# A change to a kernel

A Trainium2 kernel in raw Bass. Each change is traced through the code before it is run; then its result is given, and at the end why.

## The inputs

From the reference program:

~~~python
D_MODEL = 1024
BATCH = 1
SEQ = 256
DEPTH = 2
HEAD_DIM = 64
HEADS_A = 8
VDIM_A = 2 * HEAD_DIM
WIDTH_A = HEADS_A * VDIM_A
DILATED_GROUPS = ((128, 1), (512, 4), (2048, 16))
N_GROUPS_B = 3
HEADS_PER_GROUP_B = 4
HEADS_B = N_GROUPS_B * HEADS_PER_GROUP_B
WIDTH_B = HEADS_PER_GROUP_B * HEAD_DIM
D_FF = 4 * D_MODEL
ROPE_THETA = 500000.0
ROT_FRACTION = 4
Q_BLOCK = 128
EPS = 1e-6
NEG_INF = -1e30
Q_A_COLS = HEADS_A * 2 * HEAD_DIM
K_A_COLS = HEADS_A * 2 * HEAD_DIM
V_A_COLS = HEADS_A * VDIM_A
QKV_B_COLS = HEADS_B * HEAD_DIM
GATE_COLS = 2 * D_MODEL
IN_COLS = Q_A_COLS + K_A_COLS + V_A_COLS + 3 * QKV_B_COLS + GATE_COLS
IN_SPLITS = (
    Q_A_COLS,
    Q_A_COLS + K_A_COLS,
    Q_A_COLS + K_A_COLS + V_A_COLS,
    Q_A_COLS + K_A_COLS + V_A_COLS + QKV_B_COLS,
    Q_A_COLS + K_A_COLS + V_A_COLS + 2 * QKV_B_COLS,
    Q_A_COLS + K_A_COLS + V_A_COLS + 3 * QKV_B_COLS,
)
DEPTH_2 = 1
CTX_LEN = 256
GRID_W = 64
HY_WIDTH = 512
HY_BANDS = 16
def setup_inputs(seed=0):
    out = dict(first_inputs(seed))
    for name, value in second_inputs(seed + 1).items():
        if name != "x":
            out[name + "_2"] = value
    return out
def setup_inputs(seed=0):
    import zlib
    import numpy as np
    out = dict(_drawn_inputs(seed))
    spreads = {}
    factors = {'norm_mix_g': 6.361,
     'qk_gain_a': 8.0,
     'lambda_a': 5.119,
     'subln_g_a': 4.854,
     'qk_gain_b': 8.0,
     'gate_bias': 8.0,
     'norm2_post_2': 4.232,
     'hy_conv_b_2': 33.172,
     'hy_ffn_b1_2': 24.168,
     'hy_ffn_b2_2': 30.2,
     'hy_freq_2': 64.0,
     'rw_w_up_2': 2.823,
     'rw_ln_g_2': 50.43,
     'rw_ln_b_2': 200.0,
     'norm1_pre_2': 3.863,
     'norm1_post_2': 6.365,
     'hy_ffn_w1_2': 8.0,
     'hy_ffn_w2_2': 8.0,
     'hy_ffn_w3_2': 8.0,
     'rw_a0_2': 4.477,
     'rw_r_k_2': 2.817,
     'rw_k_k_2': 3.422}
    for name, (base, spread) in spreads.items():
        noise = np.random.default_rng([zlib.crc32(name.encode()), seed]).standard_normal(out[name].shape)
        drawn = base * np.exp(spread * noise) if base else spread * noise
        out[name] = jnp.asarray(drawn.astype(out[name].dtype))
    for name, factor in factors.items():
        out[name] = (out[name] * factor).astype(out[name].dtype)
    return out
~~~

## The kernel

This version passes the check below. Parts that the changes do not touch are left out, as marked.

~~~python
from contextlib import ExitStack
import numpy as np
import concourse.bass as bass
from concourse import mybir
F32 = mybir.dt.float32
I32 = mybir.dt.int32
ALU = mybir.AluOpType
ACT = mybir.ActivationFunctionType
AX = mybir.AxisListType
P = 128
D = 1024
KT = D // P
SEQ = 256
# ... lines 14 to 21 left out
HY_W = 512
# ... lines 23 to 25 left out
N_EXP = 16
D_EXP = 2048
CAP = 32
CT = 4
# ... lines 30 to 41 left out
def vector_columns():
    cols, at = {}, 0
    def add(name, n):
        nonlocal at
        cols[name] = (at, n)
        at += n
# ... lines 48 to 51 left out
    for name, n in (("c", 8), ("c_lat", 8), ("c_ctx", 8), ("mod_b", 48), ("norm1_pre", 8), ("norm1_post", 8),
                    ("norm2_pre", 8), ("norm2_post", 8), ("conv_w0", 12), ("conv_w1", 12), ("conv_w2", 12),
                    ("conv_b", 12), ("hy_bias", 4), ("mu0", 14), ("mu1", 14), ("w0", 8), ("a0", 8), ("k_k", 4),
# ... lines 55 to 59 left out
C_IDENT, C_MEAN64, C_MEAN1024, C_MEAN128, C_ROT = 0, 128, 256, 384, 512
C_UP, C_LOW, C_UPI, C_LOWI, C_ONES, C_OFF = 640, 768, 896, 1024, 1152, 1280
C_LATE = C_UP
C_EIGHTS, C_PICK, C_UNIT = C_OFF + 3 * 128, C_OFF + 4 * 128, C_OFF + 5 * 128
# ... lines 64 to 69 stand in the diff
    c[:, C_IDENT:C_IDENT + P] = np.eye(P)
    c[:, C_MEAN64:C_MEAN64 + P] = (i[:, None] // 64 == i[None] // 64) / 64.0
    c[:, C_MEAN1024:C_MEAN1024 + P] = 1.0 / 1024
    c[:, C_MEAN128:C_MEAN128 + P] = 1.0 / 128
    for base in (0, 64):
        for d in range(8):
            c[base + d + 8, C_ROT + base + d] = -1.0
            c[base + d, C_ROT + base + d + 8] = 1.0
# ... lines 78 to 90 left out
    for qt in range(TT):
        gap = np.abs(qt * P + i[:, None] - k[None])
        for g, dil in enumerate((1, 4, 16)):
            ok = (gap % dil == 0) & (gap <= 64 * dil)
            at = C_MASKB + qt * 768 + g * SEQ
            c[:, at:at + SEQ] = np.where(ok, 0.0, NEG)
    return c
def solve_constants():
# ... lines 99 to 105 stand in the diff
    return np.concatenate([(f(a) * (f(1) - s) + f(b) * s).astype(f), np.array([b], f)]).astype(f)
def hyena_constants():
    n = 2 * SEQ
    t = np.arange(SEQ)
    def rows(time, keep):
# ... lines 111 to 113 left out
        return np.concatenate([re, im], 1) * keep[:, None]
    fwd = np.concatenate([rows(t, np.ones(SEQ)), rows(n - t, (t > 0) * 1.0)], 0)
# ... lines 116 to 118 left out
    inv = np.concatenate([re, im], 0)
    t32 = linspace32(0, 1, SEQ)
    deltas = np.abs(linspace32(np.log(1e-2) / 1.5, np.log(1e-2) / 0.3, HY_W))
    window = np.exp(-(t32[:, None] * deltas[None]).astype(np.float64))
    bands = linspace32(1e-4, 15, 16)
    arg = ((bands[None] * (np.float32(2 * np.pi / SEQ) * np.arange(SEQ, dtype=np.float32))[:, None])
           .astype(np.float32).astype(np.float64))
    feat = np.concatenate([t32[:, None], np.cos(arg), -np.sin(arg)], 1).T
# ... lines 127 to 147 left out
    def cols(name, array, l, c0, c1, rows=D, step=512):
# ... lines 149 to 189 left out
def tiled_weights(arrays):
    tiled = {}
    for key, name, l, r0, rows, c0, w in weight_chunks():
        if name is None:
            continue
# ... lines 195 to 203 left out
def rwkv_steps():
    yield "rw", 4
    yield "rw", 5
    yield "lora", 0
    yield "rw", 6
    yield "rw", 7
    yield "scan", 0
    yield "centre", 0
    yield "mix", "ctx", 4
    yield "mix", "ctx", 6
# ... lines 214 to 229 stand in the diff
        if new:
# ... lines 231 to 238 stand in the diff
            yield "S0", q, 0
            yield "BK", q, 0
# ... lines 241 to 246 left out
        if new:
            yield "spread", g, 0
# ... lines 249 to 253 left out
        if new:
            yield "spread", g, 1
        if old:
            yield "U0", q, 1
        if old:
            yield "U", q, 1
# ... lines 260 to 265 stand in the diff
            if q >= 2:
                yield "Y", q, 1
# ... lines 268 to 272 left out
        if n == 2:
            yield "kraw", 1
        yield "AK", g, 0
        yield "AK", g, 1
        for lev in range(3, 6):
            for tile in range(4):
# ... lines 279 to 284 stand in the diff
                    yield "mix", "lat", 10
            if n == 2:
                if lev == 3:
# ... lines 288 to 295 stand in the diff
            elif ahead:
                yield ("exp", "km", "mul")[lev - 3], n
            if g >= 2 and lev in (3, 4):
                yield ("RB" if lev == 3 else "RK"), g, 0
# ... lines 300 to 309 stand in the diff
            yield "XT6", g, ci
    yield "S0", 3, 0
# ... lines 312 to 328 left out
class Jobs:
    def __init__(self):
        self.order, self.at, self.count, self.last_job_of_chunk = [], {}, {"v": 0, "s": 0}, {}
        self.row, self.before = {}, []
        add = self.add
# ... lines 334 to 403 left out
    def add(self, key, engine, chunks=()):
        n = len(self.order)
        self.at[key] = (n, engine, self.count[engine])
        self.count[engine] += 1
        self.order.append(key)
        for c in chunks:
            self.last_job_of_chunk[c] = n
# ... lines 411 to 416 left out
        self.before = now
# ... lines 418 to 432 left out
    def second_block(self):
        add = self.add
        add(("fH", 0), "s")
        add(("norm", "lat", 0), "s")
# ... lines 437 to 450 left out
        for ct in range(CT):
            add(("iy", ct), "v")
        for what, g, *at in rwkv_steps():
            if what == "vt":
# ... lines 455 to 465 stand in the diff
                    add((what, g, *at, par), "v")
            elif what == "U0":
# ... lines 468 to 472 left out
            elif what == "rw":
# ... lines 474 to 483 left out
            elif what in ("spread", "widen"):
# ... lines 485 to 503 left out
        for half in range(2):
# ... lines 505 to 540 left out
A_QK, A_VA, A_VB, A_GATES, A_OA, A_OB, A_WORK = 0, 7168, 9216, 10752, 14848, 16896, 17920
# ... lines 542 to 546 left out
R_ZL, R_ZC, R_LORA, R_GUP, R_RAWC, R_RAW = 0, 3584, 5888, 6912, 17664, 19986
R_RAWR, R_Y, R_KMS = 22566, 3584, 4608
R_KK, R_VT, R_A, R_LD, R_C, R_SET, R_BKT, R_U = 7424, 8448, 10496, 11520, 12544, 13568, 21760, 23808
R_SQ, R_ROOT, R_YOUT = 13568, 14592, 19200
E_GATES, E_MIX, E_G, E_MX, E_WORK, E_ROUTER, E_SLOTS, E_SL, E_AFF = 10496, 4096, 6144, 7424, 9472, 11776, 11904, 11936, 12448
# ... lines 552 to 554 left out
def build(nc, t, out):
# ... lines 556 to 570 left out
        earlier = [m for m in range(max(0, n - EXPERT_SLOTS - 2), n) if slot_of(m) == slot_of(n)]
        return earlier[-1] if earlier else None
    with ExitStack() as ctx:
        def sb(name, shape, dt=F32):
            return ctx.enter_context(nc.sbuf_tensor(name, shape, dt))
        def sem(name):
            return ctx.enter_context(nc.semaphore(name))
# ... lines 578 to 581 left out
        cst = sb("cst", [P, NCONST])
# ... lines 583 to 591 left out
        bank = [ctx.enter_context(nc.psum_tensor(f"bank{n}", [P, 512], F32)) for n in range(BANKS)]
        def ar(at, *shape, parts=slice(0, P)):
            n = int(np.prod(shape))
            v = arena[parts, at:at + n]
            if len(shape) == 1:
                return v
            names = " ".join(f"d{i}" for i in range(len(shape)))
            return v.rearrange(f"p ({names}) -> p {names}", **{f"d{i}": s for i, s in enumerate(shape) if i})
# ... lines 600 to 603 left out
        def const(at, n=P):
            return cst[:, at:at + n]
        eps = col("eps")
        stack = cols_of("stack")
        ident, mean64, mean1024 = const(C_IDENT), const(C_MEAN64), const(C_MEAN1024)
# ... lines 609 to 617 left out
        def wide(v, n):
# ... lines 619 to 622 left out
        bank_full = sem("bank_full")
# ... lines 624 to 647 left out
        lora_loaded, router_loaded = sem("lora_loaded"), sem("router_loaded")
        pads_zeroed, conv_done = sem("pads_zeroed"), sem("conv_done")
        filter_angle, filter_sin, abs_ready = sem("filter_angle"), sem("filter_sin"), sem("abs_ready")
# ... lines 651 to 656 stand in the diff
        bonus_in, y_done, y_squared, gate_in, yrw_ready = (sem("bonus_in"), sem("y_done"), sem("y_squared"),
                                                           sem("gate_in"), sem("yrw_ready"))
        x_mid = sem("x_mid")
# ... lines 660 to 664 left out
        def filled(eng, key, turns=0):
            n = jobs.at[key][0]
            eng.wait_ge(bank_full, n + 1 + turns * EXPERT_JOBS)
            return bank[n % BANKS]
        def emptied(eng, key, turns=0):
            _, e, k = jobs.at[key]
            eng.wait_ge(freed[e], k + 1 + turns * EXPERT_EMPTIED[e])
# ... lines 672 to 689 left out
        def slot_view(key):
            n = chunk_at[key]
            _, _, _, _, rows, _, w = chunks[n]
# ... lines 693 to 702 left out
        def chunk_source(n):
            key, name, l, _, rows, c0, w = chunks[n]
# ... lines 705 to 707 left out
        def slot_rows(key):
            n = chunk_at[key]
            _, _, _, _, rows, _, w = chunks[n]
# ... lines 711 to 714 left out
        def group(g):
            return SEQS[g // 2], g % 2
# ... lines 717 to 719 left out
        def mixed_tile(s, name):
            at = {"r": 0, "k": 4, "v": 8, "lora": 12, "lg": 13}[name]
            return (R_ZL + SEQ * at) if s == "lat" else (R_ZC + SEQ * (at - 4))
# ... lines 723 to 729 left out
        def held(k, at, n=512):
# ... lines 731 to 759 left out
        picked, solved, term = (rope[:, 0, 0:P], rope[:, 0, P:2 * P], rope[:, 1, 0:P])
# ... lines 761 to 766 left out
        block = ctx.enter_context(nc.Block())
        def second_pool(pool, chain):
            g = nc.gpsimd
            def g_add(to, other):
                return nc.gpsimd.tensor_tensor(to, to, other, ALU.add)
# ... lines 772 to 778 stand in the diff
            pool.dma_start(ar(B_W2, 64, parts=slice(0, 64)), t["ffn_w2"]).then_inc(filter_loaded, 16)
            pool.dma_start(ar(B_W3, 1024, parts=slice(0, 64)), t["ffn_w3"]).then_inc(filter_loaded, 16)
            pool.dma_start(ar(B_FEAT, SEQ, parts=slice(0, 33)), t["feat"]).then_inc(filter_loaded, 16)
# ... lines 782 to 785 left out
            lora = ar(R_LORA, 2, HY_W)
            pool.dma_start(lora[0:64], t["lora_w"].rearrange("d p n -> p d n")).then_inc(lora_loaded, 16)
            pool.dma_start(lora[64:128], t["lora_a"].rearrange("d p n -> p d n")).then_inc(lora_loaded, 16)
            pool.dma_start(ar(R_GUP, HY_W), t["lora_g"]).then_inc(lora_loaded, 16)
# ... lines 790 to 793 left out
            pool.wait_ge(h_ready, H_BEFORE[norm_number("lat", 0)] + 8)
# ... lines 795 to 799 left out
            for what, g, *at in rwkv_steps():
                if what != "NT":
                    continue
                for par in range(2):
                    tile = 2 * at[0] + par
                    emptied(pool, ("NT", g, at[0], par))
                    g_mask(xt_of(g, tile), mt_of(tile), rep(const(C_EIGHTS), 4)).then_inc(inverse_begun, 1)
                if at[0] == 1:
                    pool.wait_ge(inverse_begun, 4 * (g + 1))
                    for tile in range(4):
                        g_add(mt_of(tile), rep(ident, 4)).then_inc(unit_added, 1)
# ... lines 811 to 817 left out
            nc.gpsimd.tensor_tensor(ar(E_DIAG, KT, P), rep(ident, KT), wide(amp[:, 4, :], P), ALU.mult).then_inc(diag_ready, 1)
        def second_scalar(act, chain, free, norm, shifted):
            sc = nc.scalar
# ... lines 821 to 853 left out
            def gates(i):
                b = filled(act, ("gates2", i))
                free(sc.activation(ar(E_GATES + 512 * i, 512), b[:, :], ACT.Sigmoid), ("gates2", i))
            act.wait_ge(lora_mixed, 1)
            for s in SEQS:
                lw = ar(mixed_tile(s, "lora"), SEQ, parts=slice(0, 64))
                sc.activation(lw, lw, ACT.Tanh).then_inc(tanh_ready, 1)
            for what, g, *at in rwkv_steps():
                if what == "rw":
# ... lines 863 to 865 left out
                elif what == "ksq":
                    act.wait_ge(kk_raw, g + 1)
                    filled(act, ("S", 0, 1) if g else ("iy", 3))
                    sc.activation(ar(R_SQ, 1024), ar(R_KK, 1024), ACT.Square).then_inc(kk_squared, 1)
                elif what == "vt":
                    act.wait_ge(product_ready, 1)
# ... lines 872 to 886 stand in the diff
                                last = sc.activation(ar(to + SEQ * ct, SEQ), b[:, SEQ * i:SEQ * i + SEQ], ACT.Sigmoid,
                                                     bias=col(bias, 4 * d + ct))
                            free(last, (half, g, hf))
                elif what == "exp":
                    s, d = group(g)
                    act.wait_ge(decay_sums, g + 1)
                    act.wait_ge(kk_ready, g // 2 + 1)
# ... lines 894 to 896 left out
                    c, dm = ar(R_C, 1024), ar(R_LD, 1024)
                    at_in, bt_in, rt_in = ((dm, 1.0), (c, -1.0), (c, 1.0)) if d == 0 else ((c, -1.0), (dm, 1.0), (dm, -1.0))
                    sc.activation(ar(operand(g, "AT"), 1024), at_in[0], ACT.Exp, scale=at_in[1])
                    sc.activation(ar(operand(g, "BT"), 1024), bt_in[0], ACT.Exp, scale=bt_in[1])
                    if s == "lat":
                        sc.activation(ar(operand(g, "RT"), 1024), rt_in[0], ACT.Exp, scale=rt_in[1])
                    sc.activation(stat[:, 34 + 8 * d:42 + 8 * d], stat[:, 0:8], ACT.Exp).then_inc(decay_exp, 1)
                elif what == "BK":
                    for i, half in enumerate(("bT", "kT")):
# ... lines 906 to 926 left out
            lg = ar(mixed_tile("lat", "lg"), SEQ)
            sc.activation(lg, lg, ACT.Sigmoid).then_inc(gate_in, 1)
            act.wait_ge(y_done, 1)
            sc.activation(ar(R_SQ, 1024), ar(R_Y, 1024), ACT.Square).then_inc(y_squared, 1)
# ... lines 931 to 937 left out
            for i in range(4):
                b = filled(act, ("wo2", i))
                sc.activation(ar(E_WORK + 512 * i, 512), b[:, :], ACT.Square).then_inc(wo2_squared, 1)
# ... lines 941 to 943 left out
            for i in range(4):
                act.wait_ge(x_mid, i + 1)
                sc.activation(ar(E_WORK, KT, SEQ)[:, 2 * i:2 * i + 2], xT[:, 2 * i:2 * i + 2], ACT.Square).then_inc(mid_squared, 1)
# ... lines 947 to 990 left out
            def gate(k0, q, more):
                b = filled(act, ("eu", k0, q), more)
                sc.activation(ar(E_SL + 128 * q, 128), b[:, 0:128], ACT.Silu).then_inc(silu_ready, 1)
# ... lines 994 to 1007 left out
            for tt in range(TT):
                act.wait_ge(out_summed, tt + 1)
                sc.activation(stat[:, 26 + tt:27 + tt], stat[:, 24 + tt:25 + tt], ACT.Sqrt, bias=eps, scale=1.0 / D).then_inc(out_root, 1)
        def second_vector(dve, chain, free, norm):
# ... lines 1012 to 1016 left out
            for i in range(6):
# ... lines 1018 to 1029 left out
                dve.sem_inc(conv_done, 1)
# ... lines 1031 to 1036 left out
            def mix(s, tiles):
# ... lines 1038 to 1043 left out
                emptied(dve, ("rw", tiles[-1]))
# ... lines 1045 to 1069 left out
            dve.sem_inc(product_ready, 1)
            mix("ctx", [12])
            mix("lat", [12, 13])
            dve.sem_inc(lora_mixed, 1)
            y = ar(B_YHY, CT, SEQ)
            for ct in range(CT):
                b = filled(dve, ("iy", ct))
                free(v.tensor_scalar(y[:, ct], b[:, 0:SEQ], stat[:, 60 + ct:61 + ct], None, ALU.mult), ("iy", ct))
            emptied(dve, ("iy", 3))
            for ct in range(CT):
                last = v.scalar_tensor_tensor(out=y[:, ct], in0=z[:, ct], scalar=col("hy_bias", ct), in1=y[:, ct],
# ... lines 1081 to 1084 left out
            mix("lat", [0, 1, 2, 3])
            kk = ar(R_KK, CT, SEQ)
            ld, c_, a_ = ar(R_LD, 1024), ar(R_C, 1024), ar(R_A, 1024)
            for what, g, *at in rwkv_steps():
# ... lines 1089 to 1095 stand in the diff
                        last = v.tensor_scalar(kk[:, ct], k_[:, ct], col("k_k", ct), None, ALU.mult)
                    last.then_inc(kk_raw, 1)
                elif what == "mix":
                    mix(g, [at[0], at[0] + 1])
# ... lines 1100 to 1111 stand in the diff
                    for i in range(8):
                        last = v.tensor_tensor_scan(out=c_[:, i * P:(i + 1) * P], data0=const(C_ONES),
                                                    data1=ld[:, i * P:(i + 1) * P], initial=0.0, op0=ALU.mult, op1=ALU.add)
                    chain(last)
                elif what == "centre":
                    chain(v.tensor_scalar(stat[:, 0:8], rows(c_, P)[:, :, P - 1], 0.5, None, ALU.mult))
                    chain(v.tensor_tensor(rows(c_, P), rows(c_, P), wide(stat[:, 0:8], P), ALU.subtract))
                    v.tensor_tensor(ld, c_, ld, ALU.subtract).then_inc(decay_sums, 1)
                elif what == "km":
                    dve.wait_ge(decay_exp, g + 1)
                    km = ar(R_C, CT, SEQ)
                    for ct in range(CT):
                        last = v.tensor_scalar(km[:, ct], ar(R_A, CT, SEQ)[:, ct], col("k_a", ct), stat[:, 30 + ct:31 + ct],
                                               ALU.mult, ALU.add)
                    chain(last)
                    v.tensor_tensor(a_, a_, ar(R_KK, 1024), ALU.mult)
                    chain(v.tensor_tensor(km, km, ar(mixed_tile(s, "k"), CT, SEQ), ALU.mult))
                elif what == "mul":
                    at_, bt, kt_, rt = (ar(operand(g, x), 1024) for x in ("AT", "BT", "KT", "RT"))
                    v.tensor_tensor(kt_, bt, c_, ALU.mult)
                    if s == "lat":
# ... lines 1133 to 1141 left out
                elif what in ("NT", "AK", "RB", "RK"):
                    for par in range(2):
                        tile, key = 2 * at[0] + par, (what, g, *at, par)
                        to = mt_of(tile) if what == "NT" else score_of(what, tile)
# ... lines 1146 to 1150 left out
                elif what == "spread":
# ... lines 1152 to 1156 left out
                    for i, k in enumerate(order):
                        later = slice(k + 1, 8) if d == 0 else slice(0, k)
                        n = later.stop - later.start
                        part = term[:, 0:16 * n].rearrange("p (a b) -> p a b", b=n)
# ... lines 1161 to 1182 left out
                elif what == "S0":
                    cc, _ = chunk_tokens(g, at[0])
# ... lines 1185 to 1188 left out
                    v.tensor_tensor(state_in, state(d), wide(end_decay(g, cc), 64), ALU.mult).then_inc(state_scaled, 1)
                elif what == "Y":
                    _, tok = chunk_tokens(g, at[0])
                    for par in range(2):
                        part, key = slice(64 * par, 64 * par + 64), (what, g, *at, par)
# ... lines 1194 to 1200 left out
                elif what == "S":
                    cc, _ = chunk_tokens(g, at[0])
# ... lines 1203 to 1206 left out
                    v.tensor_tensor(state(d), state(d), wide(end_decay(g, cc), 64), ALU.mult).then_inc(state_done, 1)
            kms, r_, v_ = ar(R_KMS, CT, SEQ), ar(mixed_tile("lat", "r"), CT, SEQ), ar(mixed_tile("lat", "v"), CT, SEQ)
# ... lines 1209 to 1221 left out
            dve.sem_inc(y_done, 1)
# ... lines 1223 to 1229 left out
            for hf in range(2):
# ... lines 1231 to 1234 left out
                dve.sem_inc(yrw_ready, 1)
            emptied(dve, ("gates2", 7))
            for j in range(8):
# ... lines 1238 to 1244 left out
                dve.sem_inc(gated, 1)
# ... lines 1246 to 1264 left out
            v.tensor_tensor(aff, aff, wide(stat[:, 4:6], N_EXP), ALU.mult).then_inc(aff_ready, 1)
# ... lines 1266 to 1367 left out
        def second_tensor(pe, start, finish, chunk, product, four_sums, turn, columns, norm, normed, done):
# ... lines 1369 to 1384 left out
            h_of = normed("lat", 0)
# ... lines 1386 to 1390 left out
            for tt in range(TT):
                b = start(("zt", tt))
                pe.wait_ge(z_ready, 1)
                for ct in range(CT):
                    mm = turn(b[:, ct * P:(ct + 1) * P], ar(B_Z, CT, SEQ)[:, ct, tt * P:(tt + 1) * P])
# ... lines 1396 to 1404 left out
            for ct in range(CT):
                b = start(("iy", ct))
# ... lines 1407 to 1412 stand in the diff
                return [start((name, g, ci, par), par) for par in range(2)]
            def gates(i):
                w = chunk(("gates2", 0, i // 2))
                columns(("gates2", i), w, (2 * (i % 2), 2 * (i % 2) + 1), lambda k: hT[:, 0, k], KT)
            for what, g, *at in rwkv_steps():
                if what == "rw":
                    raw(g)
                    continue
                if what == "gates2":
                    gates(g)
                    continue
                if what == "mix":
                    continue
                s, d = group(g)
                ops = [ar(operand(g, x), CT, SEQ) for x in ("AT", "BT", "KT", "RT")]
                if what == "vt":
                    pe.wait_ge(value_mixed, g + 1)
                    vz = ar(mixed_tile(SEQS[g], "v"), CT, SEQ)
                    for tt in range(TT):
                        b = start(("vt", g, tt))
                        for ct in range(CT):
# ... lines 1434 to 1453 stand in the diff
                    a, c = {"NT": (ops[1], ops[0]), "AK": (ops[2], ops[0]), "RB": (ops[1], ops[3]), "RK": (ops[2], ops[3])}[what]
                    banks = paired(what, g, at[0])
                    pe.wait_ge(prep_done, g + 1)
                    for p in range(CT):
                        mms = [product(banks[par][:, p * P:(p + 1) * P], [(a[pars[par], p, tok], c[pars[par], p, tok])])
                               for par in range(2)]
                    for mm in mms:
                        finish(mm)
                elif what == "T":
                    lev, tile = at
                    b = start((what, g, *at))
                    emptied(pe, ("widen", g, tile) if lev == 2 else ("XT", g, lev, tile))
# ... lines 1466 to 1468 left out
                elif what == "W":
                    lev, tile = at
                    b = start((what, g, *at))
                    if lev == 3:
                        pe.wait_ge(unit_added, 4 * g + tile + 1)
                    emptied(pe, ("T", g, lev - 1, tile))
# ... lines 1475 to 1477 left out
                elif what == "XT":
                    lev, tile = at
                    b = start((what, g, *at))
                    emptied(pe, ("W", g, lev, tile))
# ... lines 1482 to 1484 left out
                elif what == "pick":
                    b = start((what, g))
                    for tile in range(4):
                        pe.wait_ge(inverse_begun, 4 * g + tile + 1)
                        mm = product(b[32 * tile:32 * tile + 32, 0:P], [(const(C_PICK + 32 * p, 32), xt_of(g, tile)[:, p]) for p in range(CT)])
# ... lines 1490 to 1508 stand in the diff
                    emptied(pe, ("T", g, 5, 2 * at[0] + 1))
                    for par in range(2):
# ... lines 1511 to 1515 left out
                elif what == "XT6":
                    near, far = pars if d == 0 else pars[::-1]
# ... lines 1518 to 1525 left out
                elif what == "BK":
                    _, tok = chunk_tokens(g, at[0])
# ... lines 1528 to 1531 left out
                        finish(mm)
                elif what == "U0":
# ... lines 1534 to 1539 stand in the diff
                        for i in range(2):
                            mms = []
                            for par in range(2):
                                part = pars[par]
                                a, c = ((score_of("AK", 2 * at[0] + par)[:, p], vt[:, p, part]),
                                        (ops[0][part, p, tok], state_in[part, p]))[i]
                                mms.append(nc.tensor.matmul(banks[par][:, p * 64:(p + 1) * 64], a, c, start=(i == 0), stop=(i == 1)))
                    for mm in mms:
# ... lines 1548 to 1553 stand in the diff
                        for p in range(CT):
                            o = 256 * par + 64 * p
                            mm = product(b[:, o:o + 64], [(xt_of(g, 2 * at[0] + par)[:, p], first_u[:, par, p])])
                    finish(mm)
                elif what == "Y":
                    cc, tok = chunk_tokens(g, at[0])
                    vt = ar(R_VT + 1024 * (g // 2), TT, CT, P)[:, cc]
                    banks = paired(what, g, at[0])
                    emptied(pe, ("RK", g, at[0], 1))
                    emptied(pe, ("U", g, at[0]))
                    for p in range(CT):
                        for i in range(3):
                            mms = []
                            for par in range(2):
                                part, tile = pars[par], 2 * at[0] + par
                                a, c = ((state_in[part, p], ops[3][part, p, tok]),
                                        (solved_u[:, par, p], score_of("RB", tile)[:, p]),
                                        (vt[:, p, part], score_of("RK", tile)[:, p]))[i]
                                mms.append(nc.tensor.matmul(banks[par][part, p * P:(p + 1) * P], a, c, start=(i == 0), stop=(i == 2)))
                    for mm in mms:
                        finish(mm)
                elif what == "S":
                    cc, _ = chunk_tokens(g, at[0])
                    vt = ar(R_VT + 1024 * (g // 2), TT, CT, P)[:, cc]
# ... lines 1578 to 1580 left out
                    for p in range(CT):
                        for i in range(2):
                            for par in range(2):
                                part = pars[par]
# ... lines 1585 to 1591 left out
            for hf in range(2):
                b = start(("gmean", hf))
                finish(product(b[:, :], [(mean64, ar(R_Y + 512 * hf, 512))]))
            gates(4)
            for hf in range(2):
                b = start(("gvar", hf))
                pe.wait_ge(y_squared, 1)
                finish(product(b[:, :], [(mean64, ar(R_SQ + 512 * hf, 512))]))
            gates(5)
            pe.wait_ge(gate_in, 1)
            for hf in range(2):
                b = start(("gup", hf))
                for i in range(2):
                    ct = 2 * hf + i
                    mm = product(b[:, i * SEQ:(i + 1) * SEQ], [(ar(R_GUP, HY_W)[:, ct * P:(ct + 1) * P], ar(mixed_tile("lat", "lg"), SEQ))])
# ... lines 1607 to 1611 left out
            for j in range(8):
                b = start(("branch2", j))
                product(b[:, 0:SEQ], [(wh[:, k, j * P:(j + 1) * P], ar(B_YHY, CT, SEQ)[:, k]) for k in range(CT)])
# ... lines 1615 to 1623 stand in the diff
                    mm = nc.tensor.matmul(b[:, 0:SEQ], mean1024, work[:, k], start=(k == 0), stop=(k == KT - 1))
                return mm
            for i in range(4):
# ... lines 1627 to 1642 left out
            keep_busy(b, 4)
# ... lines 1644 to 1647 left out
            banks = [start(("router", tt), tt) for tt in range(TT)]
            keep_busy(banks[0], 3)
            for k in range(KT):
                h = normed("moe", 0)(k)
                mms = [nc.tensor.matmul(banks[tt][:, 0:N_EXP], h[:, tt * P:(tt + 1) * P], ar(E_ROUTER, KT, N_EXP)[:, k],
# ... lines 1653 to 1684 left out
            def expert(k0, e, more):
# ... lines 1686 to 1743 left out
                for what, q, tt in combine_steps(k0):
# ... lines 1745 to 1750 left out
                    toks, _ = columns_of_combined(q, tt)
# ... lines 1752 to 1760 left out
        def _(sp):
            def middle_experts():
                first = chunk_at[("w1", 1, 0)]
                with sp.Fori(1, N_EXP - 1) as e:
                    for i in range(12):
# ... lines 1766 to 1768 left out
                        _, _, _, _, rows, c0, w = chunks[n]
# ... lines 1770 to 1796 left out
        def _(pool):
# ... lines 1798 to 1800 left out
            pool.dma_start(cst[:, 0:C_LATE], t["consts"][:, 0:C_LATE]).then_inc(const_loaded, 16)
            pool.dma_start(ar(A_WORK, TT, D), t["x"].rearrange("(a p) d -> p a d", p=P)).then_inc(x_loaded, 16)
            pool.wait_ge(slot_loaded[FIRST_ADA - 1], 16)
            pool.dma_start(cst[:, C_LATE:], t["consts"][:, C_LATE:]).then_inc(late_loaded, 16)
            for l in range(DEPTH):
# ... lines 1806 to 1812 left out
                for j in range(8):
                    pool.wait_ge(gated, 8 * l + j + 1)
                    mix = ar(A_QK + SEQ * j, SEQ)
                    nc.gpsimd.tensor_tensor(mix, mix, ar(A_WORK + SEQ * (j % 4), SEQ), ALU.add).then_inc(mix_ready, 1)
            second_pool(pool, chain)
        @block.scalar
        def _(act):
# ... lines 1820 to 1832 left out
            def shifted(tag, l, shift, target):
                for k in range(KT):
                    act.wait_ge(scaled_ready, SCALED_BEFORE[norm_number(tag, l)] + k + 1)
                    nc.scalar.activation(target[:, k], target[:, k], ACT.Identity, bias=shift(k)).then_inc(h_ready, 1)
# ... lines 1837 to 1855 left out
            for to, name in ((cond(0), "c"), (cond(1)[:, :, 0:16], "c_lat"), (cond(1)[:, :, 16:32], "c_ctx")):
                nc.scalar.activation(to, wide(cols_of(name), to.shape[2]), ACT.Silu).then_inc(cond_ready, 1)
# ... lines 1858 to 1962 left out
        def _(dve):
# ... lines 1964 to 1986 left out
            def modulations(now):
                for name, l, c in before:
                    key = (name, l, c)
                    to, bias = (mods[l % 2], ("ada_b", l)) if name == "ada" else (mod, "mod_b")
# ... lines 1991 to 2061 left out
            for l in range(DEPTH):
# ... lines 2063 to 2077 left out
                for i in range(14 + 3):
                    if 1 <= i <= 14:
# ... lines 2080 to 2089 left out
                        dve.sem_inc(qk_normed, 1)
# ... lines 2091 to 2175 left out
                for j in range(8):
# ... lines 2177 to 2182 left out
                    dve.sem_inc(gated, 1)
# ... lines 2184 to 2206 left out
        def _(pe):
            done = [0]
            def start(key, ahead=0):
                n = done[0] + ahead
                assert jobs.order[n] == key, (n, jobs.order[n], key)
                if n >= BANKS:
                    emptied(pe, jobs.order[n - BANKS])
                return bank[n % BANKS]
            def finish(mm):
                mm.then_inc(bank_full, 1)
                done[0] += 1
# ... lines 2218 to 2221 left out
            def product(out_, pairs):
                for i, (a, b) in enumerate(pairs):
                    mm = nc.tensor.matmul(out_, a, b, start=(i == 0), stop=(i == len(pairs) - 1))
                return mm
# ... lines 2226 to 2316 left out
            for l in range(DEPTH):
# ... lines 2318 to 2352 left out
                for h in range(HEADS_A + 2):
                    if h < HEADS_A:
                        banks = [start(("sA", l, h, c), c) for c in range(2)]
                        for qt in range(TT):
                            mms = []
# ... lines 2358 to 2387 left out
                def scores_of_pair(turn):
                    pair, qt = divmod(turn, 2)
                    heads = heads_of_turn(turn)
                    for half, groups in enumerate(((0, 1), (2,))):
                        banks = [start(("sB", l, u, half), n) for n, u in enumerate(heads)]
                        for i, g in enumerate(groups):
                            mms = []
                            for n in range(2):
                                part = slice(64 * n, 64 * n + 64)
# ... lines 2397 to 2401 left out
                def branch_of_pair(turn):
                    w = chunk(("wa", l, turn))
                    banks = [start(("branchA", l, 2 * turn + i), i) for i in range(2)]
                    for ks in (range(6), range(6, KT)):
                        if turn == 0:
                            pe.wait_ge(oa_ready, 4 * l + (4 if ks.stop == KT else 3))
                        mms = []
# ... lines 2409 to 2470 left out
def host_arrays(i):
# ... lines 2472 to 2475 left out
        at, n = VEC[name]
# ... lines 2477 to 2500 left out
    inv = np.zeros(P, np.float32)
# ... lines 2502 to 2512 left out
    at, n = VEC["stack"]
# ... lines 2514 to 2539 left out
~~~

## The check

Each version is built for the chip and then run in the instruction-level simulator with its race detector on. The run must end, and the outputs must be finite and agree with the reference within bounds. A version can fail by a data race, a semaphore race, a deadlock, NaN or inf, wrong values, a read of memory that it has not written, or a refusal by the build. The simulator fills memory that was never written with NaN and refuses most reads of bytes that still belong to an earlier tile.

## Change 1, to the kernel above

~~~diff
--- before.py
+++ after.py
@@ -64,6 +64,7 @@
 C_MASKB = C_OFF + 6 * 128
 C_SPREAD, C_WIDEN = C_MASKB, C_MASKB + 8 * 128
 NCONST = C_MASKB + 2 * 768
+C_HEADS, C_WIDE = C_MEAN128, C_ROT
 def shape_constants():
     c = np.zeros((P, NCONST), np.float32)
     i = np.arange(P)
@@ -99,7 +100,9 @@
     i = np.arange(P)
     spread = [(i[:, None] // 8 == i[None] // 8) & (i[:, None] % 8 == k) for k in range(8)]
     widen = [(i[:, None] % 32 // 8 == p) & (i[:, None] % 8 == i[None] % 8) for p in range(CT)]
-    return np.concatenate(spread + widen, 1).astype(np.float32)
+    heads = (i[:, None] // 64 == i[None] // 16) & (i[None] < 32)
+    wide = (i[:, None] % 32 == 0) & (i[None] < 64) | (i[:, None] % 32 == 16) & (i[None] >= 64)
+    return np.concatenate(spread + widen + [heads, wide], 1).astype(np.float32)
 def linspace32(a, b, n):
     f = np.float32
     s = np.arange(n - 1, dtype=f) / f(n - 1)
@@ -214,16 +217,15 @@
     yield "kraw", 0
     yield "ksq", 0
     yield "rw", 8
+    yield "kk", 0
     yield "rw", 9
-    yield "kk", 0
+    yield "kinv", 0
+    yield "kwide", 0
     yield "rw", 10
-    yield "kinv", 0
     yield "exp", 0
-    yield "rw", 11
-    yield "mix", "ctx", 8
-    yield "mix", "ctx", 10
     yield "km", 0
     yield "mul", 0
+    yield "rw", 11
     for g in range(4):
         q, n, new, old = g - 1, g + 1, g < 4, g > 0
         ahead = n < 4
@@ -231,8 +233,7 @@
             yield "NT", g, 0
             yield "NT", g, 1
             if g == 0:
-                yield "vt", 0
-                yield "mix", "lat", 4
+                yield "mix", "ctx", 8
             if ahead:
                 yield "lora", n
         if old:
@@ -260,6 +261,8 @@
         if new:
             for tile in range(4):
                 yield "widen", g, tile
+            if g == 0:
+                yield "mix", "ctx", 10
             if ahead:
                 yield "scan", n
         if old:
@@ -279,6 +282,8 @@
                 yield "W", g, lev, tile
             if n == 1:
                 if lev == 3:
+                    yield "vt", 0
+                    yield "mix", "lat", 4
                     yield "mix", "lat", 6
                     yield "mix", "lat", 8
                 if lev == 5:
@@ -288,8 +293,6 @@
                     yield "ksq", 1
                 if lev == 4:
                     yield "vt", 1
-                    yield "kinv", 1
-                    yield "exp", n
                 if lev == 5:
                     yield "km", n
                     yield "mul", n
@@ -300,10 +303,15 @@
                 yield ("RB" if lev == 3 else "RK"), g, 1
             for tile in range(4):
                 yield "XT", g, lev, tile
+            if lev == 4 and n == 2:
+                yield "kwide", 1
             for tile in range(4):
                 yield "T", g, lev, tile
             if lev == 3 and n == 2:
                 yield "kk", 1
+                yield "kinv", 1
+            if lev == 4 and n == 2:
+                yield "exp", n
         for ci in range(2):
             yield "W6", g, ci
         for ci in range(2):
@@ -455,11 +463,13 @@
                 for tt in range(TT):
                     add(("vt", g, tt), "s")
             elif what == "kk":
+                add(("kk", g), "s")
+            elif what == "kwide":
+                for ct in range(CT):
+                    add(("kwide", g, ct), "v")
+            elif what == "lora":
                 for hf in range(2):
-                    add(("kk", g, hf), "s")
-            elif what == "lora":
-                for half in ("lw", "la"):
-                    for hf in range(2):
+                    for half in ("lw", "la"):
                         add((half, g, hf), "s")
             elif what in ("NT", "AK", "RB", "RK", "Y"):
                 for par in range(2):
@@ -651,6 +661,7 @@
         z_ready, product_ready, hyena_done = sem("z_ready"), sem("product_ready"), sem("hyena_done")
         lora_mixed, value_mixed, tanh_ready = sem("lora_mixed"), sem("value_mixed"), sem("tanh_ready")
         kk_raw, kk_squared, kk_ready = sem("kk_raw"), sem("kk_squared"), sem("kk_ready")
+        kk_inverted = sem("kk_inverted")
         decay_sums, decay_exp, prep_done = sem("decay_sums"), sem("decay_exp"), sem("prep_done")
         inverse_begun, state_scaled, state_done = sem("inverse_begun"), sem("state_scaled"), sem("state_done")
         solve_loaded, unit_added, blocks_solved = sem("solve_loaded"), sem("unit_added"), sem("blocks_solved")
@@ -772,7 +783,9 @@
             def g_mask(to, of, mask):
                 return nc.gpsimd.tensor_tensor(to, of, mask, ALU.mult)
             pool.wait_ge(h_ready, H_BEFORE[norm_number("mlp", DEPTH - 1)] + 8)
-            pool.dma_start(cst[:, C_SPREAD:], t["solve"]).then_inc(solve_loaded, 16)
+            pool.dma_start(cst[:, C_SPREAD:], t["solve"][:, 0:NCONST - C_SPREAD]).then_inc(solve_loaded, 16)
+            for at, n in ((C_HEADS, 0), (C_WIDE, 1)):
+                pool.dma_start(const(at), t["solve"][:, NCONST - C_SPREAD + P * n:NCONST - C_SPREAD + P * n + P]).then_inc(solve_loaded, 16)
             emptied(pool, ("mod", 0, 11))
             pool.dma_start(ar(B_STAGE, TT, D), t["ctx"].rearrange("(a p) d -> p a d", p=P)).then_inc(ctx_loaded, 16)
             pool.dma_start(ar(B_W1, 64, parts=slice(0, 33)), t["ffn_w1"]).then_inc(filter_loaded, 16)
@@ -872,15 +885,14 @@
                     for tt in range(TT):
                         copy(("vt", g, tt), ar(R_VT + 1024 * g + 512 * tt, 512))
                 elif what == "kk":
-                    for hf in range(2):
-                        b = filled(act, ("kk", g, hf))
-                        free(sc.activation(ar(R_ROOT + 512 * hf, 512), b[:, :], ACT.Sqrt, scale=64.0), ("kk", g, hf))
+                    b = filled(act, ("kk", g))
+                    free(sc.activation(ar(R_ROOT, SEQ), b[:, 0:SEQ], ACT.Sqrt), ("kk", g))
                 elif what == "lora":
                     d = g % 2
                     if g:
                         act.wait_ge(prep_done, g)
-                    for half, to, bias in (("lw", R_LD, "w0"), ("la", R_A, "a0")):
-                        for hf in range(2):
+                    for hf in range(2):
+                        for half, to, bias in (("lw", R_LD, "w0"), ("la", R_A, "a0")):
                             b = filled(act, (half, g, hf))
                             for i in range(2):
                                 ct = 2 * hf + i
@@ -1089,7 +1101,7 @@
                 if what in ("rw", "mix", "gates2"):
                     s, d = None, None
                 else:
-                    s, d = group(2 * g) if what in ("kraw", "kinv") else group(g)
+                    s, d = group(2 * g) if what in ("kraw", "kinv", "kwide") else group(g)
                 if what == "kraw":
                     k_ = ar(mixed_tile(s, "k"), CT, SEQ)
                     for ct in range(CT):
@@ -1100,12 +1112,16 @@
                     if at[0] == 10:
                         dve.sem_inc(value_mixed, 1)
                 elif what == "kinv":
-                    emptied(dve, ("kk", g, 1))
-                    inv = ar(R_ROOT, 1024)
+                    emptied(dve, ("kk", g))
+                    inv = ar(R_ROOT, SEQ)
                     chain(v.tensor_scalar(inv, inv, 1e-12, None, ALU.max))
-                    chain(v.reciprocal(inv, inv))
-                    v.tensor_tensor(ar(R_KK, 1024), ar(R_KK, 1024), inv, ALU.mult).then_inc(kk_ready, 1)
-                    dve.wait_ge(kk_ready, g + 1)
+                    v.reciprocal(inv, inv).then_inc(kk_inverted, 1)
+                elif what == "kwide":
+                    for ct in range(CT):
+                        b = filled(dve, (what, g, ct))
+                        free(v.tensor_tensor(kk[:, ct], kk[:, ct], b[:, 0:SEQ], ALU.mult), (what, g, ct))
+                    emptied(dve, (what, g, CT - 1))
+                    dve.sem_inc(kk_ready, 1)
                 elif what == "scan":
                     emptied(dve, ("la", g, 1))
                     chain(v.tensor_scalar(ld, ld, DECAY_SCALE, None, ALU.mult))
@@ -1407,6 +1423,9 @@
                 pe.wait_ge(product_ready, 1)
                 finish(product(b[:, 0:SEQ], [(ar(B_HF, 4, HY_W)[:, m, ct * P:(ct + 1) * P], ar(B_INV, 4, SEQ)[:, m])
                                              for m in range(4)]))
+            def keep_busy(b, n):
+                for _ in range(n):
+                    nc.tensor.matmul(b[:, :], ident, cst[:, 0:512], start=True, stop=True)
             pe.wait_ge(lora_loaded, 48)
             pars = [slice(0, 64), slice(64, 128)]
             def paired(name, g, ci):
@@ -1434,20 +1453,28 @@
                             mm = turn(b[:, ct * P:(ct + 1) * P], vz[:, ct, tt * P:(tt + 1) * P])
                         finish(mm)
                 elif what == "kk":
-                    for hf in range(2):
-                        b = start(("kk", g, hf))
-                        pe.wait_ge(kk_squared, g + 1)
-                        finish(product(b[:, :], [(mean64, ar(R_SQ + 512 * hf, 512))]))
+                    b = start(("kk", g))
+                    pe.wait_ge(solve_loaded, 48)
+                    pe.wait_ge(kk_squared, g + 1)
+                    for ct in range(CT):
+                        mm = product(b[32 * ct:32 * ct + 32, 0:SEQ], [(const(C_HEADS, 32), ar(R_SQ + SEQ * ct, SEQ))])
+                    finish(mm)
+                elif what == "kwide":
+                    pe.wait_ge(kk_inverted, g + 1)
+                    banks = [start((what, g, ct), ct) for ct in range(CT)]
+                    for ct in range(CT):
+                        part = slice(32 * ct, 32 * ct + 32)
+                        finish(product(banks[ct][:, 0:SEQ], [(cst[part, C_WIDE:C_WIDE + P], ar(R_ROOT, SEQ, parts=part))]))
                 elif what == "lora":
                     pe.wait_ge(tanh_ready, g // 2 + 1)
-                    for half, part in (("lw", pars[0]), ("la", pars[1])):
-                        rhs = ar(mixed_tile(s, "lora"), SEQ, parts=part)
-                        for hf in range(2):
-                            b = start((half, g, hf))
-                            for i in range(2):
-                                ct = 2 * hf + i
-                                mm = product(b[:, i * SEQ:(i + 1) * SEQ],
-                                             [(ar(R_LORA, 2, HY_W, parts=part)[:, d, ct * P:(ct + 1) * P], rhs)])
+                    for hf in range(2):
+                        banks = [start((half, g, hf), n) for n, half in enumerate(("lw", "la"))]
+                        for i in range(2):
+                            ct = 2 * hf + i
+                            mms = [product(banks[n][:, i * SEQ:(i + 1) * SEQ],
+                                           [(ar(R_LORA, 2, HY_W, parts=part)[:, d, ct * P:(ct + 1) * P],
+                                             ar(mixed_tile(s, "lora"), SEQ, parts=part))]) for n, part in enumerate(pars)]
+                        for mm in mms:
                             finish(mm)
                 elif what in ("NT", "AK", "RB", "RK"):
                     _, tok = chunk_tokens(g, at[0])
@@ -1490,19 +1517,25 @@
                     finish(mm)
                 elif what == "spread":
                     b = start((what, g, *at))
-                    pe.wait_ge(solve_loaded, 16)
                     emptied(pe, ("pick", g))
                     for i, k in enumerate(solve_order(g)[at[0]]):
                         mm = product(b[:, i * P:(i + 1) * P], [(const(C_SPREAD + P * k), picked)])
                     finish(mm)
                 elif what == "widen":
-                    tile = at[0]
-                    part = slice(32 * tile, 32 * tile + 32)
-                    b = start((what, g, tile))
+                    if at[0]:
+                        continue
+                    banks = [start((what, g, tile), tile) for tile in range(4)]
+                    if g == 0:
+                        keep_busy(banks[0], 2)
                     pe.wait_ge(blocks_solved, g + 1)
                     for p in range(CT):
-                        mm = product(b[:, p * P:(p + 1) * P], [(cst[part, C_WIDEN + P * p:C_WIDEN + P * (p + 1)], solved[part])])
-                    finish(mm)
+                        mms = []
+                        for tile in range(4):
+                            part = slice(32 * tile, 32 * tile + 32)
+                            mms.append(product(banks[tile][:, p * P:(p + 1) * P],
+                                               [(cst[part, C_WIDEN + P * p:C_WIDEN + P * (p + 1)], solved[part])]))
+                    for mm in mms:
+                        finish(mm)
                 elif what == "W6":
                     near, far = pars if d == 0 else pars[::-1]
                     b = start((what, g, *at))
@@ -1534,6 +1567,8 @@
                     cc, tok = chunk_tokens(g, at[0])
                     vt = ar(R_VT + 1024 * (g // 2), TT, CT, P)[:, cc]
                     banks = paired(what, g, at[0])
+                    if g < 3 and at[0] == 1:
+                        keep_busy(banks[0], 2)
                     emptied(pe, ("AK", g, at[0], 1))
                     pe.wait_ge(state_scaled, 2 * g + at[0] + 1)
                     for p in range(CT):
@@ -1548,6 +1583,8 @@
                         finish(mm)
                 elif what == "U":
                     b = start((what, g, *at))
+                    if g < 3 and at[0] == 1:
+                        keep_busy(b, 1)
                     emptied(pe, ("XT6", g, at[0]))
                     emptied(pe, ("U0", g, at[0], 1))
                     for par in range(2):
@@ -1615,9 +1652,6 @@
                 finish(product(b[:, SEQ:512], [(wr[:, k, j * P:(j + 1) * P], ar(R_YOUT, CT, SEQ)[:, k]) for k in range(CT)]))
             pe.wait_ge(mix_ready, 8 * (DEPTH + 1))
             work = ar(E_WORK, KT, SEQ)
-            def keep_busy(b, n):
-                for _ in range(n):
-                    nc.tensor.matmul(b[:, :], ident, cst[:, 0:512], start=True, stop=True)
             def mean_of(b, ready, i):
                 pe.wait_ge(ready, i + 1)
                 for k in (2 * i, 2 * i + 1):
~~~

### Trace

**Step 1. Hunks.**
- `C_HEADS, C_WIDE = C_MEAN128, C_ROT`: cst columns 384–511 and 512–639 get a second life.
- `solve_constants`: two 128-column blocks appended.
- `rwkv_steps`: kk, kinv, exp, rw 11, ctx/lat mixes and vt 0 moved; `kwide` added.
- `Jobs`: kk becomes one "s" job, kwide four "v" jobs, lora order becomes hf outer.
- Semaphore `kk_inverted` added.
- Pool: three DMAs on `solve_loaded`.
- ACT: kk on [128,256] without scale; lora loop swapped.
- DVE: kinv ends at the reciprocal; kwide multiplies from PSUM.
- PE: kk in four column tiles, kwide and widen in row tiles, lora paired, `keep_busy` defined earlier and used in widen, U0, U.

**Step 2. Constants and their DMA.** C_SPREAD equals C_MASKB, so NCONST − C_SPREAD = 1536 = 12·128: eight spread and four widen blocks. Heads lie at 1536–1663 and wide at 1664–1791, which is what the two slices take for n = 0, 1. Are the overwritten mean128 and rot columns still live? The write follows `pool.wait_ge(h_ready, H_BEFORE[norm_number("mlp", DEPTH - 1)] + 8)`, past the last layer's attention. The printed second block names neither C_MEAN128 nor C_ROT (`keep_busy` reads cst 0–511), though some of its lines are left out. `solve_loaded` totals 48; the one printed wait is for 48, the only value that proves all three landed. The removed wait for 16 in spread is covered, since kk 0 comes earlier on PE. Some lines that could name the semaphore are left out.

**Step 3. kk arithmetic.** For columns c < 32, heads is 1 where i//64 == c//16. Rows 32ct+0..15 of the bank get head 0's sum of squares, rows 16..31 head 1's. The old form was the mean times 64, so dropping `scale=64.0` agrees. Outputs start at partitions 0, 32, 64, 96 in one bank: M = 32, K = 128. Each start=True clears only its own quadrant, as the Trainium skill's PSUM page gives it, and different column tiles may share a bank. All 128 rows of `b[:, 0:SEQ]` are written before ACT reads them.

**Step 4. kwide.** Wide has row i%32 == 0 feeding columns < 64 and i%32 == 16 feeding columns ≥ 64; `&` binds before `|`. So out[m] = inverse root of m's head in tile ct. The zero-weighted rows are at most 1e12, hence finite. lhsT and rhs both start at partition 32ct. Do different row tiles meet in one bank? `banks[ct]` differs for each ct, so they do not. DVE reads one SBUF and one PSUM operand, which is legal.

**Step 5. Ordering around R_ROOT and R_KK.** Chain: ACT sqrt frees kk; DVE `emptied(dve, ("kk", g))`, max chained, reciprocal increments kk_inverted; PE `wait_ge(kk_inverted, g + 1)`; DVE filled, multiply. The in-place write of kk follows ACT's Square, because PE's kk waited on kk_squared. R_ROOT (14592–14847) lies in operand set 0, so exp 0 and exp 2 could overwrite it under PE's read. exp waits kk_ready ≥ g//2+1, which DVE increments after `emptied(dve, (what, g, CT - 1))`; the last multiply needs the last matmul's bank_full. Later DVE reads of kk in km are covered by that same emptied wait, so the removed self-wait leaves no gap.

**Step 6. Deadlock at group 1 (n = 2).** Per-engine order: lev 3 T, kk 1, kinv 1; lev 4 W, vt 1, XT, kwide 1, T, exp 2; lev 5 km, mul. PE at kwide needs kinv, earlier on DVE; kinv needs kk, earlier on ACT and PE. `start((what, g, ct), ct)` reaches at most job n+3−BANKS. If BANKS is 8 (PSUM has eight banks of the declared 512 fp32 size), that is n−5, already finished by PE. ACT reaches exp 2 after T's copies and waits for kk_ready, which needs nothing later on ACT. At g = 0 kk, rw 9, kinv, kwide, rw 10, exp runs the same way. No cycle.

**Step 7. Delayed mixes against reused raw rows.** R_RAWC is 17664–19985 (9·258) and R_RAW 19986–22565. Set 1 at 13568+4096 = 17664 would lie over them. Does exp 1 (ACT, lev 3 of g = 0) overwrite ctx raw 8–11 (18696–19727) before the mix? mix ctx 10 precedes scan 1 on DVE, and exp 1 waits `decay_sums, g + 1` = 2, incremented after scan 1. That is closed.

mix lat 4 now sits at lev 3, after that increment, and reads 19986–20501. exp 1 for ctx writes only AT and BT. The left-out `operand` decides the slots. The earlier text already had lat 6 and 8 (20502–21533) read at this point without order against exp 1. Both the third slot (19712–20735) and the fourth touch those rows, so in a race-free version AT and BT occupy 17664–19711. Lat 4 lies above that. KT is written by DVE itself in mul 1, at lev 5.

**Step 8. vt 0 moved.** PE waits `value_mixed` 1, which DVE increments at ctx 10, before lev 3. The consumer U0 of group 0 names only AK and state_scaled, and AK's jobs now precede vt. Who orders ACT's copy? Between vt 0 and U0 lie the rest of lev 3, lev 4, lev 5 and W6/XT6: well over eight jobs, and every `start` waits `emptied(pe, jobs.order[n - BANKS])`, so PE has seen vt's frees. R_KMS (4608) covers ctx v, but it is written only for lat.

**Step 9. lora and widen.** Jobs give lw0, la0, lw1, la1; PE's paired starts and ACT's loop match. `scan` waits ("la", g, 1), still the last. Row tiles 0–63 and 64–127 write different banks. For widen, PE takes all four on at[0] = 0 and finishes four; the four yields are consecutive, so job numbers agree. Each bank gets one row tile only. Each finish carries the p = 3 matmul, and matmuls complete in program order.

**Step 10. keep_busy.** It is defined at function level before the loop, so the later calls still see it. It reads cst 0–511, including the rewritten 384–511, after PE waited for 48. It writes a bank that `start` has already found empty, and the real products follow with start=True. In U0 the i = 0 matmuls open each 64-column group, and i = 1 closes it before that bank's next group. DVE (widen) and ACT (U0, U) read only after bank_full of the real matmuls, which come later in PE order.

**Step 11. Weighing.** No fault was met. The riskiest new access is mix lat 4's read of raw rows beside exp 1's writes, closed by the slot argument of step 7; second is PE's read of R_ROOT, closed by `emptied(dve, (what, g, CT - 1))` before kk_ready. The left-out bodies of `mix` and `operand`, and any unseen use of mean128 or rot, remain a residue. The forecast is a pass.

Verdict before the run: it passes the check (chance of passing: 85 in 100).

### Result

The version passed the check. It also gave the right result on a Trainium2 chip.

## Why change 1 passed

A near version failed with a data race:

~~~text
PsumBankConflict: PSUM bank conflict (core 0): PE WRITE(bank6) and the earlier PE WRITE(bank6) both use PSUM bank 6, partitions 0-31, and nothing orders them: the earlier instruction is PE instruction #3395 and engine PE is only synchronized with PE instructions through #3386. PSUM collision: two Tensor Engine matmuls from different row tiles (stationary operands at SBUF partitions 0 and 32, tiling mode 32x128) write the same PSUM bank quadrant (partitions 0-127 and 0-127) without ordering. The PE array runs different row tiles of one tiling mode concurrently; on trn2 this is NRT error 1004 (PSUM_COLLISION) at 4 or more fp32 columns per matmul and silently wrong sums at 1-2 columns.
[cut]
~~~

From that version to this one:

~~~diff
--- before.py
+++ after.py
@@ -466,6 +466,6 @@
                 add(("kk", g), "s")
             elif what == "kwide":
-                for hf in range(2):
-                    add(("kwide", g, hf), "v")
+                for ct in range(CT):
+                    add(("kwide", g, ct), "v")
             elif what == "lora":
                 for hf in range(2):
@@ -1118,9 +1118,8 @@
                     v.reciprocal(inv, inv).then_inc(kk_inverted, 1)
                 elif what == "kwide":
-                    for hf in range(2):
-                        b = filled(dve, (what, g, hf))
-                        half = ar(R_KK + 512 * hf, 512)
-                        free(v.tensor_tensor(half, half, b[:, :], ALU.mult), (what, g, hf))
-                    emptied(dve, (what, g, 1))
+                    for ct in range(CT):
+                        b = filled(dve, (what, g, ct))
+                        free(v.tensor_tensor(kk[:, ct], kk[:, ct], b[:, 0:SEQ], ALU.mult), (what, g, ct))
+                    emptied(dve, (what, g, CT - 1))
                     dve.sem_inc(kk_ready, 1)
                 elif what == "scan":
@@ -1463,10 +1462,8 @@
                 elif what == "kwide":
                     pe.wait_ge(kk_inverted, g + 1)
-                    for hf in range(2):
-                        b = start((what, g, hf))
-                        for i in range(2):
-                            part = slice(32 * (2 * hf + i), 32 * (2 * hf + i) + 32)
-                            mm = product(b[:, i * SEQ:(i + 1) * SEQ], [(cst[part, C_WIDE:C_WIDE + P], ar(R_ROOT, SEQ, parts=part))])
-                        finish(mm)
+                    banks = [start((what, g, ct), ct) for ct in range(CT)]
+                    for ct in range(CT):
+                        part = slice(32 * ct, 32 * ct + 32)
+                        finish(product(banks[ct][:, 0:SEQ], [(cst[part, C_WIDE:C_WIDE + P], ar(R_ROOT, SEQ, parts=part))]))
                 elif what == "lora":
                     pe.wait_ge(tanh_ready, g // 2 + 1)
~~~

The easiest place to break is `kwide` on PE. It contracts 32 rows per `ct`: `part = slice(32 * ct, 32 * ct + 32)`, so four matmuls use four row tiles, at SBUF partitions 0, 32, 64 and 96, and each writes all 128 partitions. The rule, stated by the message and by the Trainium skill's PSUM page, is that different row tiles of one tiling mode must not write one bank quadrant unordered.

`banks = [start((what, g, ct), ct) for ct in range(CT)]` gives each row tile its own bank, and four `kwide` jobs match it. DVE then reads each bank behind its own `filled` wait, and `emptied(dve, (what, g, CT - 1))` precedes `kk_ready`.

The near version took one bank per `hf` and wrote both `i` halves there, from row tiles `2 * hf + i`. For `hf` 0 these start at partitions 0 and 32, the pair in the message, with bank 6 and a 32x128 mode. The columns were disjoint, which does not help. The message names no source line, but the two versions differ only in `kwide`, and there only the `hf` 0 pair starts at partitions 0 and 32.

The neighbours keep the same rule: `widen` uses `banks[tile]`, `lora` uses `banks[n]`. `kk` shares one bank, but by column tiles in disjoint quadrants, which the page allows.

The trace in hindsight. The forecast was right. Step 4 decided it: it asked whether different row tiles meet in one bank and closed that with `banks[ct]`, the very point on which the near version failed. Step 9 did the same for `widen` and `lora`.

Step 7 rested on the left-out `operand` and `mix` bodies and argued operand slots from the earlier version being race-free. Step 6 supposed BANKS to be 8. Step 2 left open unseen uses of the overwritten columns.

The pass settles these doubts for this run: no race, no deadlock and no wrong value arose from them. The correct chip result is separate evidence, from an actual chip run.

To carry over. When a matmul is cut into contractions of 32 rows at different SBUF partitions, check that row tiles of one tiling mode do not write one PSUM bank quadrant unordered, for example by giving each row tile its own PSUM bank; disjoint columns of one bank are not enough. Outputs cut by column tile may share a bank, on disjoint partitions.
